# A change to a kernel

A Trainium2 kernel in Tile. Each change is traced through the code before it is run; then its result is given, and at the end why.

## The inputs

From the reference program:

~~~python
D_MODEL = 1024
BATCH = 1
SEQ = 1024
DEPTH = 1
N_META = 16
GLA_HEADS = 4
GLA_DK = D_MODEL // 2
GLA_DV = D_MODEL
GLA_DKH = GLA_DK // GLA_HEADS
GLA_DVH = GLA_DV // GLA_HEADS
GLA_RANK = 16
GATE_TAU = 16.0
CHUNK = 64
META_PAD = CHUNK - N_META
CONF_CH = D_MODEL
CONF_K = 31
D_FF = 2816
FFN_K = 3
IN_WIDTHS = (GLA_DK, GLA_DK, GLA_DV, GLA_DV, GLA_RANK, 2 * CONF_CH, D_MODEL, D_MODEL)
N_IN = sum(IN_WIDTHS)
RMS_EPS = 1e-6
LN_EPS = 1e-5
kernel_name = "gla_conformer_gated_hybrid_block"
_drawn_inputs = setup_inputs
def setup_inputs(seed: int = 0) -> dict:
    key = jax.random.key(seed)
    ks = jax.random.split(key, 24)
    nrm = lambda k, shape, s: jax.random.normal(k, shape, jnp.float32) * s
    return {
        "x": nrm(ks[0], (BATCH, SEQ, D_MODEL), 1.0),
        "meta_tokens": nrm(ks[1], (N_META, D_MODEL), 1.0),
        "norm_mix_g": 1.0 + nrm(ks[2], (DEPTH, D_MODEL), 0.02),
        "w_in": nrm(ks[3], (DEPTH, D_MODEL, N_IN), D_MODEL ** -0.5),
        "w_alpha_up": nrm(ks[4], (DEPTH, GLA_RANK, GLA_DK), GLA_RANK ** -0.5),
        "b_alpha": nrm(ks[5], (DEPTH, GLA_DK), 0.1),
        "gla_norm_g": 1.0 + nrm(ks[6], (DEPTH, GLA_DV), 0.02),
        "w_gla_o": nrm(ks[7], (DEPTH, GLA_DV, D_MODEL), GLA_DV ** -0.5),
        "conf_dw_w": nrm(ks[8], (DEPTH, CONF_K, CONF_CH), CONF_K ** -0.5),
        "conf_dw_b": nrm(ks[9], (DEPTH, CONF_CH), 0.02),
        "conf_ln_g": 1.0 + nrm(ks[10], (DEPTH, CONF_CH), 0.02),
        "conf_ln_b": nrm(ks[11], (DEPTH, CONF_CH), 0.02),
        "w_conf_o": nrm(ks[12], (DEPTH, CONF_CH, D_MODEL), CONF_CH ** -0.5),
        "w_out": nrm(ks[13], (DEPTH, D_MODEL, D_MODEL), D_MODEL ** -0.5),
        "norm_ffn_g": 1.0 + nrm(ks[14], (DEPTH, D_MODEL), 0.02),
        "w_up": nrm(ks[15], (DEPTH, D_MODEL, 2 * D_FF), D_MODEL ** -0.5),
        "ffn_dw_w": nrm(ks[16], (DEPTH, FFN_K, D_FF), FFN_K ** -0.5),
        "ffn_dw_b": nrm(ks[17], (DEPTH, D_FF), 0.02),
        "w_down": nrm(ks[18], (DEPTH, D_FF, D_MODEL), D_FF ** -0.5),
        "final_norm_g": 1.0 + nrm(ks[19], (D_MODEL,), 0.02),
    }
def setup_inputs(seed=0):
    import zlib
    import numpy as np
    out = dict(_drawn_inputs(seed))
    spreads = {}
    factors = {'norm_mix_g': 3.497,
     'b_alpha': 3.729,
     'gla_norm_g': 8.0,
     'conf_dw_b': 19.407,
     'conf_ln_g': 59.064,
     'conf_ln_b': 64.0,
     'norm_ffn_g': 12.124,
     'ffn_dw_b': 16.78,
     'final_norm_g': 8.046}
    for name, (base, spread) in spreads.items():
        noise = np.random.default_rng([zlib.crc32(name.encode()), seed]).standard_normal(out[name].shape)
        drawn = base * np.exp(spread * noise) if base else spread * noise
        out[name] = __import__('jax').numpy.asarray(drawn.astype(out[name].dtype))
    for name, factor in factors.items():
        out[name] = (out[name] * factor).astype(out[name].dtype)
    return out
~~~

## The kernel

This version passes the check below. Parts that the changes do not touch are left out, as marked.

~~~python
from collections import deque
from contextlib import ExitStack
import numpy as np
import concourse.bass as bass
import concourse.tile as tile
from concourse import mybir
from concourse.masks import make_identity
F32 = mybir.dt.float32
F32R = mybir.dt.float32r
U8 = mybir.dt.uint8
AF = mybir.ActivationFunctionType
ALU = mybir.AluOpType
P = 128
D = 1024
KT = D // P
SEQ = 1024
META = 16
L = SEQ + META
T0 = META - 2
LQ = L - T0
HEADS = 4
DVH = 256
CH = 128
NCH = SEQ // CH
TAU = 16.0
CONV_K = 31
DFF = 2816
FT = DFF // P
G = 2
RMS_EPS = 1e-6
LN_EPS = 1e-5
# ... lines 32 to 37 stand in the diff
PV = {}
_o = 0
for _n, _w in [("mix_g", KT), ("b_alpha", HEADS), ("gla_g", KT), ("dw_w", KT * CONV_K), ("dw_b", KT),
               ("ln_g", KT), ("ln_b", KT), ("ffn_g", KT), ("fdw_w", FT * 3), ("fdw_b", FT), ("fin_g", KT)]:
    PV[_n] = _o
    _o += _w
NPV = _o
def level_masks():
    m = np.zeros((P, len(FINE), CH), np.float32)
    j, i = np.arange(P)[:, None], np.arange(P)[None, :]
    for n, s in enumerate(FINE):
        m[:, n] = (j // (2 * s) == i // (2 * s)) & (j % (2 * s) < s) & (i % (2 * s) >= s)
    return m.reshape(P, -1)
def build(ctx, tc, xT, w_mix, w_o3, w_up, w_dn, w_au, pvec, masks, outT):
    nc = tc.nc
    V, S, PO, PE = nc.vector, nc.scalar, nc.gpsimd, nc.tensor
    cst = ctx.enter_context(tc.tile_pool(name="cst", bufs=1))
    slots = ctx.enter_context(tc.tile_pool(name="slots", bufs=35))
# ... lines 56 to 79 stand in the diff
    ident = cst.tile([P, P], F32, name="ident")
    make_identity(nc, ident)
    msk = cst.tile([P, len(FINE) * CH], U8, name="msk")
    Pt = cst.tile([P, SEQ], F32, name="Pt")
    PO.memset(Pt, 0.0)
    wau = cst.tile([P, 512], F32R, name="wau")
    nhalf = cst.tile([P, 16], F32, name="nhalf")
    V.memset(nhalf, -0.5)
    nba = cst.tile([P, HEADS], F32, name="nba")
    def pcol(name, i):
        return pv[:, PV[name] + i : PV[name] + i + 1]
    epsr = cst.tile([P, 1], F32, name="epsr")
    V.memset(epsr, RMS_EPS)
    epsl = cst.tile([P, 1], F32, name="epsl")
    V.memset(epsl, LN_EPS)
    def exp_ln_tables():
        tc.keep_in_program_order(S.preload_act_table_set("natural_log_exp_and_others"))
    def load_alpha(src):
        with tc.high_priority(offset=4000):
            raw = wraw.tile([P, 1024], F32, tag="raw", name="wr_a")
            hl = wspl.tile([P, 1024], F32R, tag="hi", name="wh_a")
            nc.sync.dma_start(raw, src)
            S.activation(hl, raw, AF.Copy)
# ... lines 103 to 118 stand in the diff
        if wlo is None:
            for k, (wk, (hi, lo)) in enumerate(pairs):
                PE.matmul(out, whi[:, wk], hi[:, c0:c1], start=k == 0, stop=False)
                PE.matmul(out, whi[:, wk], lo[:, c0:c1], start=False, stop=k == n - 1)
            return
        for k, (wk, (hi, lo)) in enumerate(pairs):
# ... lines 125 to 130 stand in the diff
        for c0, n in chunks:
            pt = psum()
            mm3(pt[:, :n], whi, wlo, pairs, (off + c0, off + c0 + n))
            evac(pt[:, :n], c0, n)
            tick()
    def blocks_by_chunk(items, act):
        ws = [next_w() for _ in items]
        for c in range(len(items[0][0])):
            for (whi, wlo), (chunks, off, evac) in zip(ws, items):
                c0, n = chunks[c]
                pairs = [(slice(k * P, (k + 1) * P), act[k]) for k in range(KT)]
                pt = psum()
                mm3(pt[:, :n], whi, wlo, pairs, (off + c0, off + c0 + n))
                evac(pt[:, :n], c0, n)
    def split(src, hi, lo, eng=None):
        S.activation(hi, src, AF.Copy)
        (eng or V).tensor_tensor(lo, src, hi.bitcast(F32), op=ALU.subtract)
    def rsqrt_from(pt, out, n, eps, tmp):
        ms, a, _ = tmp
        V.tensor_scalar(ms, pt, eps, None, op0=ALU.add)
        S.activation(a, ms, AF.Ln)
        S.activation(a, a, AF.Exp, scale=-0.5)
        V.tensor_tensor(out, a, a, op=ALU.mult)
        V.scalar_tensor_tensor(out, out, -0.5, ms, op0=ALU.mult, op1=ALU.mult)
        V.scalar_tensor_tensor(out, out, 1.5, a, op0=ALU.add, op1=ALU.mult)
    def chunk_tmps(n):
        return [tmp512()[:, :n] for i in range(2)] + [None]
    conv_q, gla_q, ln_q = deque(), deque(), deque()
    rate = {"conv": 0.0, "gla": 0.0, "ln": 0.0, "conv_due": 0.0, "gla_due": 0.0, "ln_due": 0.0}
    def step(q):
        while q:
            if next(q[0], None) is not None:
# ... lines 163 to 173 left out
    exp_ln_tables()
    xs = [slot(nm="x") for _ in range(KT)]
    u = [(slot(F32R, "uh"), slot(F32R, "ul")) for _ in range(KT)]
    for ci, (c0, n) in enumerate(CHUNKS_S):
        with tc.high_priority(offset=0 if ci else 20000):
            for k in range(KT):
                nc.sync.dma_start(xs[k][:, c0 : c0 + n], xT[k, :, c0 : c0 + n])
        if ci == 0:
            nc.scalar.dma_start(pv, pvec)
    wraw_a = slot(nm="wau")
    nc.scalar.dma_start(wraw_a[:, :512], w_au)
    S.activation(wau, wraw_a[:, :512], AF.Copy)
    V.tensor_tensor(wau[64:80, :], wraw_a[64:80, :512], wau[64:80, :].bitcast(F32), op=ALU.subtract)
    mraw = slot(nm="mraw")
    nc.scalar.dma_start(mraw[:, : len(FINE) * CH], masks)
    V.tensor_copy(msk, mraw[:, : len(FINE) * CH])
    V.tensor_scalar(nba, pv[:, PV["b_alpha"] : PV["b_alpha"] + HEADS], -1.0, None, op0=ALU.mult)
    for c0, n in CHUNKS_S:
        pt = psumg()
        for k in range(0, KT, 2):
            xa, xb = (xs[k + e][:, c0 : c0 + n] for e in range(2))
            sa, sb = tmp512(), tmp512()
            S.activation(sa[:, :n], xa, AF.Square)
            V.tensor_tensor(sb[:, :n], xb, xb, op=ALU.mult)
            V.tensor_tensor(sa[:, :n], sa[:, :n], sb[:, :n], op=ALU.add)
            PE.matmul(pt[:, :n], ones, sa[:, :n], start=(k == 0), stop=(k == KT - 2))
        rs = tmp512()
        rsqrt_from(pt[:, :n], rs[:, :n], n, RMS_EPS, chunk_tmps(n))
        for k in range(KT):
            xc = xs[k][:, c0 : c0 + n]
            V.scalar_tensor_tensor(xc, xc, pcol("mix_g", k), rs[:, :n], op0=ALU.mult, op1=ALU.mult)
            split(xc, u[k][0][:, c0 : c0 + n], u[k][1][:, c0 : c0 + n], PO if k % 2 else V)
    NB_A, NB_Q, NB_K, NB_V, NB_R, NB_C1, NB_C2, NB_G, NB_H = 0, 1, 5, 9, 17, 25, 33, 41, 49
    order = [NB_A]
    for h in range(HEADS):
        order += [NB_Q + h, NB_K + h, NB_V + 2 * h, NB_V + 2 * h + 1]
        for i in (2 * h, 2 * h + 1):
            order += [NB_C2 + i, NB_C1 + i]
        if h:
# ... lines 213 to 232 stand in the diff
    og_d = [dr.tile([P, LQ], F32, name=f"og_d{i}") for i in range(KT)]
    gg_d = [dr.tile([P, LQ], F32, name=f"gg_d{i}") for i in range(KT)]
    gc_d = [dr.tile([P, LQ], F32, name=f"gc_d{i}") for i in range(KT)]
    a_sb = slot(F32R, "a")
    def ev_a(pt, c0, n):
        sl = slice(c0, c0 + n)
        S.activation(a_sb[:, sl], pt, AF.Copy)
        V.tensor_tensor(a_sb[32:48, sl], pt[32:48], a_sb[32:48, sl].bitcast(F32), op=ALU.subtract)
    def copy_ev(dst, scale=1.0):
        return lambda pt, c0, n: S.activation(dst[:, c0 : c0 + n], pt, AF.Copy, scale=scale)
    q, k = slot(nm="q"), slot(nm="k")
    blocks_by_chunk([(CHUNKS_S, 0, ev_a), ([(max(a - T0, 0), n - (0 if a else T0)) for a, n in CHUNKS_S], T0,
                                           copy_ev(q, float(P) ** -0.5)), (CHUNKS_S, 0, copy_ev(k))], u)
    def log_alpha(h):
        r = slot(nm="r")
        l = slot(nm="l")
        nb = slot(nm="nb")
        for c0, n in CHUNKS_L:
            pt = psumg()
            PE.matmul(pt[:, :n], wau[:, h * P : (h + 1) * P], a_sb[:, c0 : c0 + n], start=True, stop=True)
            S.activation(r[:, c0 : c0 + n], pt[:, :n], AF.Relu, bias=nba[:, h : h + 1], scale=-1.0)
            S.activation(l[:, c0 : c0 + n], pt[:, :n], AF.Abs, bias=pcol("b_alpha", h))
        S.activation(l[:, :L], l[:, :L], AF.Exp, scale=-1.0)
        S.activation(l[:, :L], l[:, :L], AF.Ln, bias=1.0)
        for c0, n in [(0, META)] + [(META + i * CH, CH) for i in range(NCH)]:
            V.tensor_tensor_scan(nb[:, c0 : c0 + n], r[:, c0 : c0 + n], l[:, c0 : c0 + n], initial=0.0,
                                 op0=ALU.add, op1=ALU.add)
        return nb
    ysum = slot(nm="ysum")
    def conv(i, c):
        y = slot(nm="y")
        V.tensor_scalar(y[:, :LQ], c[:, 0:LQ], pcol("dw_w", i * CONV_K), pcol("dw_b", i), op0=ALU.mult, op1=ALU.add)
        yield 1
        for j in range(1, CONV_K):
            V.scalar_tensor_tensor(y[:, :LQ], c[:, j : j + LQ], pcol("dw_w", i * CONV_K + j), y[:, :LQ],
                                   op0=ALU.mult, op1=ALU.add)
            yield 1
        nc.sync.dma_start(y_d[i], y[:, :LQ])
        if i == 0:
            PO.tensor_copy(ysum[:, :LQ], y[:, :LQ])
        else:
            PO.tensor_tensor(ysum[:, :LQ], ysum[:, :LQ], y[:, :LQ], op=ALU.add)
        yield 1
    def c_pair(i):
        sg = slot(nm="sg")
        c = slot(nm="c")
        PO.memset(c[:, 0:META], 0.0)
        block(next_w(), u, CHUNKS_L, 0,
              lambda pt, c0, n: S.activation(sg[:, c0 : c0 + n], pt, AF.Sigmoid))
        block(next_w(), u, CHUNKS_L, 0,
              lambda pt, c0, n: V.tensor_tensor(c[:, META + c0 : META + c0 + n], pt, sg[:, c0 : c0 + n], op=ALU.mult))
        conv_q.append(conv(i, c))
    def gla(h, q, k, vt):
        nb = log_alpha(h)
        yield 1
        kx = k[:, META : META + SEQ]
        qx = q[:, 1 : 1 + SEQ]
        nx = nb[:, META : META + SEQ]
        np_ = nb[:, META - 1 : META - 1 + SEQ]
        vtok = [slot(nm="vt"), slot(nm="vt")]
        vmeta = small([16, DVH], "vmeta", bufs=1)
        pt = psumg()
# ... lines 295 to 352 left out
        def level(s):
# ... lines 354 to 357 left out
            E = slot(nm="E")
            Ev = E[:, :SEQ].rearrange("p (b t) -> p b t", t=2 * s)
            ref = nv[:, :, s - 1 : s].broadcast_to([P, SEQ // (2 * s), s])
            V.tensor_tensor(Ev[:, :, 0:s], ref, nv[:, :, 0:s], op=ALU.subtract)
            PO.tensor_tensor(Ev[:, :, s : 2 * s], pv_[:, :, s : 2 * s], ref, op=ALU.subtract)
            S.activation(E[:, :SEQ], E[:, :SEQ], AF.Exp, scale=-1.0 / TAU)
            V.tensor_tensor(Ev[:, :, 0:s], Ev[:, :, 0:s], kv[:, :, 0:s], op=ALU.mult)
            PO.tensor_tensor(Ev[:, :, s : 2 * s], Ev[:, :, s : 2 * s], qv[:, :, s : 2 * s], op=ALU.mult)
            return E
        Pc = Pt.rearrange("p (c t) -> p c t", t=CH)
        for s in BANDS:
            X = level(s)
            yield 1
            pt = psumg()
            w = NCH * s
            for c in range(NCH):
                for b in range(64 // s):
                    t0 = c * CH + 2 * s * b
                    PE.matmul(pt[2 * s * b : 2 * s * b + s, c * s : (c + 1) * s], X[:, t0 : t0 + s],
                              X[:, t0 + s : t0 + 2 * s], start=True, stop=True)
            for b in range(64 // s):
                p0 = 2 * s * b
                src = pt[p0 : p0 + s, :w].rearrange("p (c t) -> p c t", t=s)
                dst = Pc[p0 : p0 + s, :, p0 + s : p0 + 2 * s]
                if b % 2:
                    S.activation(dst, src, AF.Copy)
                else:
                    V.tensor_copy(dst, src)
            yield 1
        for n, s in enumerate(FINE):
            if s > 1:
                X = level(s)
                yield 1
# ... lines 391 to 393 left out
            for c4 in range(2):
                pt = psumg()
                for e in range(4):
                    sl = slice((c4 * 4 + e) * CH, (c4 * 4 + e + 1) * CH)
                    PE.matmul(pt[:, e * CH : (e + 1) * CH], lt[:, sl], rt[:, sl], start=True, stop=True)
                mk = msk[:, n * CH : (n + 1) * CH].rearrange("p (b t) -> p b t", t=2 * s)[:, :, s : 2 * s]
                for e in range(4):
                    sl = slice((c4 * 4 + e) * CH, (c4 * 4 + e + 1) * CH)
                    V.copy_predicated(
                        Pt[:, sl].rearrange("p (b t) -> p b t", t=2 * s)[:, :, s : 2 * s], mk,
                        pt[:, e * CH : (e + 1) * CH].rearrange("p (b t) -> p b t", t=2 * s)[:, :, s : 2 * s])
                yield 1
        o = [slot(nm="o"), slot(nm="o")]
        for c in range(NCH):
            op = psumg()
            PE.matmul(op[:, :DVH], qd[:, c * CH : (c + 1) * CH], st, start=True, stop=False)
            PE.matmul(op[:, :DVH], Pt[:, c * CH : (c + 1) * CH], vc(c), start=False, stop=True)
            kv_ps = psumg()
            PE.matmul(kv_ps[:, :DVH], kdT[:, c * CH : (c + 1) * CH], vc(c), start=True, stop=True)
            st2 = small([P, DVH], "st", bufs=3)
            V.scalar_tensor_tensor(st2, st, dec[:, c : c + 1], kv_ps[:, :DVH], op0=ALU.mult, op1=ALU.add)
            st = st2
            oc = o[c // 4][:, (c % 4) * DVH : (c % 4 + 1) * DVH]
            S.activation(oc, op[:, :DVH], AF.Copy)
            junk = small([P, DVH], "junk", bufs=1)
            S.activation(junk, op[:, :DVH], AF.Square, accum_out=ss[:, c : c + 1])
            yield 1
        om_ps = psumg()
        PE.matmul(om_ps[:2, :DVH], pms, vmeta, start=True, stop=False)
        PE.matmul(om_ps[:2, :DVH], qe, st, start=False, stop=True)
        om = small([2, DVH], "om", bufs=1)
        junk = small([P, DVH], "junk", bufs=1)
        S.activation(om, om_ps[:2, :DVH], AF.Copy)
        S.activation(junk[:2, :], om, AF.Square, accum_out=ss[:2, NCH : NCH + 1])
        rst = small([P, NCH + 1], "rst")
        V.tensor_scalar(rst, ss, 1.0 / DVH, RMS_EPS, op0=ALU.mult, op1=ALU.add)
        PO.tensor_tensor(rst, rst, nhalf[:, : NCH + 1], op=ALU.pow)
        for c in range(NCH):
            oc = o[c // 4][:, (c % 4) * DVH : (c % 4 + 1) * DVH]
            V.tensor_scalar(oc, oc, rst[:, c : c + 1], None, op0=ALU.mult)
        V.tensor_scalar(om, om, rst[:2, NCH : NCH + 1], None, op0=ALU.mult)
        yield 1
        for d in range(2):
            og = slot(nm="og")
            gcol = pcol("gla_g", 2 * h + d)
            pt = psumg()
            PE.transpose(pt[:, 0:2], om[:, d * P : (d + 1) * P], ident[:2, :2])
            S.activation(og[:, 0 : LQ : LQ - 1], pt[:, 0:2], AF.Copy, scale=gcol)
            for c4 in range(2):
                pt = psumg()
                for e in range(4):
                    PE.transpose(pt[:, e * P : (e + 1) * P], o[c4][:, e * DVH + d * P : e * DVH + (d + 1) * P], ident)
                S.activation(og[:, 1 + c4 * 512 : 1 + c4 * 512 + 512], pt, AF.Copy, scale=gcol)
            ogs[2 * h + d] = og
            yield 1
    ogs = {}
    def r_block(i):
        og = ogs.pop(i)
        sr = slot(nm="sr")
        def ev(pt, c0, n):
            sl = slice(c0, c0 + n)
            S.activation(sr[:, sl], pt, AF.Silu)
            PO.tensor_tensor(og[:, sl], og[:, sl], sr[:, sl], op=ALU.mult)
        block(next_w(), u, CHUNKS_Q, T0, ev)
        nc.sync.dma_start(og_d[i], og[:, :LQ])
    rate["conv"], rate["gla"] = 2.2, 1.4
    for h in range(HEADS):
        vt = [slot(nm="vT"), slot(nm="vT")]
        if h:
            q, k = slot(nm="q"), slot(nm="k")
            block(next_w(), u, CHUNKS_Q, T0, copy_ev(q, float(P) ** -0.5))
            block(next_w(), u, CHUNKS_L, 0, copy_ev(k))
        for d in range(2):
            block(next_w(), u, CHUNKS_L, 0, copy_ev(vt[d]))
# ... lines 468 to 473 left out
        gla_q.append(gla(h, q, k, vt))
    ys = [None] * KT
    def layer_norm():
        for i in range(KT):
            ys[i] = slot(nm="yr")
            nc.sync.dma_start(ys[i][:, :LQ], y_d[i])
        m = slot(nm="mean")
        for c0, n in CHUNKS_Q:
            pt = psumg()
            PE.matmul(pt[:, :n], ones, ysum[:, c0 : c0 + n], start=True, stop=True)
            S.activation(m[:, c0 : c0 + n], pt[:, :n], AF.Copy)
        yield 1
        sums = [slot(nm="s2a"), slot(nm="s2b")]
        for i in range(KT):
            V.tensor_tensor(ys[i][:, :LQ], ys[i][:, :LQ], m[:, :LQ], op=ALU.subtract)
            acc = sums[i % 2]
            if i < 2:
                S.activation(acc[:, :LQ], ys[i][:, :LQ], AF.Square)
            else:
                q2 = slot(nm="q2")
                S.activation(q2[:, :LQ], ys[i][:, :LQ], AF.Square)
                (V if i % 2 else PO).tensor_tensor(acc[:, :LQ], acc[:, :LQ], q2[:, :LQ], op=ALU.add)
            yield 1
        exp_ln_tables()
        for c0, n in CHUNKS_Q:
            pt = psumg()
            PE.matmul(pt[:, :n], ones, sums[0][:, c0 : c0 + n], start=True, stop=False)
            PE.matmul(pt[:, :n], ones, sums[1][:, c0 : c0 + n], start=False, stop=True)
            rsqrt_from(pt[:, :n], m[:, c0 : c0 + n], n, LN_EPS, chunk_tmps(n))
            yield 1
        for i in range(KT):
            V.tensor_tensor(ys[i][:, :LQ], ys[i][:, :LQ], m[:, :LQ], op=ALU.mult)
            S.activation(ys[i][:, :LQ], ys[i][:, :LQ], AF.Silu, bias=pcol("ln_b", i), scale=pcol("ln_g", i))
            yield 1
    def gate_block(dst):
        t = slot(nm="gate")
        block(next_w(), u, CHUNKS_Q, T0,
              lambda pt, c0, n: S.activation(t[:, c0 : c0 + n], pt, AF.Sigmoid))
        nc.sync.dma_start(dst, t[:, :LQ])
    def reload(src, nm):
        t = slot(nm=nm)
        nc.sync.dma_start(t[:, :LQ], src)
        return t
    def split_all(raws):
        out = [(slot(F32R, "sh"), slot(F32R, "sl")) for _ in raws]
        for c0, n in CHUNKS_Q:
            for raw, (hi, lo) in zip(raws, out):
                split(raw[:, c0 : c0 + n], hi[:, c0 : c0 + n], lo[:, c0 : c0 + n])
        return out
    for i in range(KT):
        gate_block(gg_d[i])
    drain(gla_q)
    for i in (6, 7):
        r_block(i)
    drain(conv_q)
    ln_q.append(layer_norm())
    rate["ln"] = 1.1
    for i in range(KT):
        if i == KT - 1:
            drain(ln_q)
            ogr = [reload(og_d[j], "ogr") for j in range(KT)]
        gate_block(gc_d[i])
    ogp = split_all(ogr)
    br = []
    for i in range(KT):
        gg = reload(gg_d[i], "gg")
        block(next_w(), ogp, CHUNKS_Q, 0,
# ... lines 541 to 667 stand in the diff
def kernel(**inputs):
    import concourse.bacc as bacc
    from concourse.bass_utils import run_bass_kernel_spmd
    a = {k: np.asarray(v) for k, v in inputs.items()}
    f = lambda n: a[n][0]
    xT = np.concatenate([a["meta_tokens"], a["x"][0]], axis=0).T.reshape(KT, P, L)
    w_in = f("w_in")
    wa = np.zeros((D, P), w_in.dtype)
    w_au = np.zeros((P, 512), w_in.dtype)
    for p in range(0, P, 32):
        wa[:, p : p + 16] = w_in[:, 3072:3088]
        w_au[p : p + 16] = f("w_alpha_up")
# ... lines 680 to 686 stand in the diff
        cols(f("norm_mix_g")), cols(f("b_alpha")), cols(f("gla_norm_g")), taps(f("conf_dw_w")), cols(f("conf_dw_b")),
        cols(f("conf_ln_g")), cols(f("conf_ln_b")), cols(f("norm_ffn_g")), taps(f("ffn_dw_w")), cols(f("ffn_dw_b")),
        cols(a["final_norm_g"])], axis=1)
    arrays = {"xT": xT, "w_mix": w_mix, "w_o3": w_o3, "w_up": w_up, "w_dn": w_dn, "w_au": w_au,
              "pvec": pvec, "masks": level_masks()}
    arrays = {k: np.ascontiguousarray(v) for k, v in arrays.items()}
    nc = bacc.Bacc("TRN2", target_bir_lowering=False, num_devices=1)
    args = [nc.dram_tensor(f"in_{k}", v.shape, mybir.dt.from_np(v.dtype), kind="ExternalInput").ap()
            for k, v in arrays.items()]
    outT = nc.dram_tensor("outT", (KT, P, SEQ), F32, kind="ExternalOutput").ap()
    with tile.TileContext(nc) as tc, ExitStack() as ctx:
        build(ctx, tc, *args, outT)
    r = run_bass_kernel_spmd(nc, [{f"in_{k}": v for k, v in arrays.items()}], core_ids=[0])
    got = np.asarray(r.results[0]["outT"])
    return np.ascontiguousarray(got.reshape(D, SEQ).T).reshape(1, SEQ, D)
~~~

## The check

Each version is built for the chip and then run in the instruction-level simulator with its race detector on. The run must end, and the outputs must be finite and agree with the reference within bounds. A version can fail by a data race, a semaphore race, a deadlock, NaN or inf, wrong values, a read of memory that it has not written, or a refusal by the build. The simulator fills memory that was never written with NaN and refuses most reads of bytes that still belong to an earlier tile. Tile gives a tile its slot at its first write; tiles of one tag take their slots in the order in which the code first writes them, while other ready work may be reordered; a deadlock over slots is found when the kernel is built.

## Change 1, to the kernel above

~~~diff
--- before.py
+++ after.py
@@ -32,6 +32,9 @@
 SLOT = 1056
 CHUNKS_S = [(0, 256), (256, 392), (648, 392)]
 CHUNKS_L = [(0, 348), (348, 346), (694, 346)]
+HT = 516
+QT = HT // 2
+CHUNKS_H = [(0, QT), (QT, QT), (HT, QT), (HT + QT, LQ - HT - QT)]
 CHUNKS_Q = [(0, 342), (342, 342), (684, 342)]
 BANDS = [64, 32, 16]
 FINE = [8, 4, 2, 1]
@@ -56,24 +59,34 @@
     wraw = ctx.enter_context(tc.tile_pool(name="wraw", bufs=2))
     wspl = ctx.enter_context(tc.tile_pool(name="wspl", bufs=3))
     sm = ctx.enter_context(tc.tile_pool(name="sm", bufs=2))
-    ps = ctx.enter_context(tc.tile_pool(name="ps", bufs=4, space=bass.MemoryType.PSUM))
-    psg = ctx.enter_context(tc.tile_pool(name="psg", bufs=4, space=bass.MemoryType.PSUM))
+    uid = [0]
+    banks = {}
+    def open_banks(**pools):
+        if "stack" in banks:
+            banks["stack"].close()
+        banks["stack"] = ExitStack()
+        for name, (bufs, width) in pools.items():
+            uid[0] += 1
+            pool = tc.tile_pool(name=f"{name}_{uid[0]}", bufs=bufs, space=bass.MemoryType.PSUM)
+            banks[name] = (banks["stack"].enter_context(pool), width)
     dr = ctx.enter_context(tc.tile_pool(name="dr", bufs=1, space=bass.MemoryType.DRAM))
-    uid = [0]
     def slot(dt=F32, nm="s"):
         uid[0] += 1
         return slots.tile([P, SLOT], dt, tag="slot", name=f"{nm}_{uid[0]}")
-    def psum(nm="mm"):
+    def bank(name):
         uid[0] += 1
-        return ps.tile([P, 512], F32, tag="mm", name=f"p{nm}_{uid[0]}")
-    def psumg(nm="g"):
-        uid[0] += 1
-        return psg.tile([P, 512], F32, tag="g", name=f"pg{nm}_{uid[0]}")
+        pool, width = banks[name]
+        return pool.tile([P, width], F32, tag=name, name=f"{name}_{uid[0]}")
+    def psum():
+        return bank("mm")
+    def psumg():
+        return bank("g")
+    open_banks(mm=(4, 512), g=(4, 512))
     def small(shape, tag, dt=F32, bufs=None):
         uid[0] += 1
         return sm.tile(shape, dt, tag=tag, name=f"{tag}_{uid[0]}", bufs=bufs)
     def tmp512():
-        return small([P, 512], "t512", bufs=6)
+        return small([P, 520], "t512", bufs=6)
     pv = cst.tile([P, NPV], F32, name="pv")
     ones = cst.tile([P, P], F32, name="ones")
     V.memset(ones, 1.0 / D)
@@ -103,16 +116,22 @@
             lo, full = (t.rearrange("p (k n) -> p k n", n=P)[:, :, 96:112] for t in (hl, raw))
             V.tensor_tensor(lo, full, lo.bitcast(F32), op=ALU.subtract)
         return hl, None
+    def load_raw(src):
+        uid[0] += 1
+        raw = wraw.tile([P, 1024], F32, tag="raw", name=f"wr_{uid[0]}")[:, : src.shape[-1]]
+        nc.sync.dma_start(raw, src)
+        return raw
+    def split_w(raw, eng=None):
+        uid[0] += 1
+        n = raw.shape[-1]
+        hi = wspl.tile([P, 1024], F32R, tag="hi", name=f"wh_{uid[0]}")[:, :n]
+        lo = wspl.tile([P, 1024], F32R, tag="lo", name=f"wl_{uid[0]}")[:, :n]
+        S.activation(hi, raw, AF.Copy)
+        (eng or V).tensor_tensor(lo, raw, hi.bitcast(F32), op=ALU.subtract)
+        return hi, lo
     def load_w(src, eng=None):
         with tc.high_priority(offset=4000):
-            uid[0] += 1
-            raw = wraw.tile([P, 1024], F32, tag="raw", name=f"wr_{uid[0]}")
-            hi = wspl.tile([P, 1024], F32R, tag="hi", name=f"wh_{uid[0]}")
-            lo = wspl.tile([P, 1024], F32R, tag="lo", name=f"wl_{uid[0]}")
-            nc.sync.dma_start(raw, src)
-            S.activation(hi, raw, AF.Copy)
-            (eng or V).tensor_tensor(lo, raw, hi.bitcast(F32), op=ALU.subtract)
-        return hi, lo
+            return split_w(load_raw(src), eng)
     def mm3(out, whi, wlo, pairs, cols, first=True, last=True):
         n = len(pairs)
         c0, c1 = cols
@@ -125,6 +144,10 @@
             PE.matmul(out, whi[:, wk], hi[:, c0:c1], start=first and k == 0, stop=False)
             PE.matmul(out, whi[:, wk], lo[:, c0:c1], start=False, stop=False)
             PE.matmul(out, wlo[:, wk], hi[:, c0:c1], start=False, stop=last and k == n - 1)
+    def operand(t, n=2 * HT, eng=None):
+        hi, lo = slot(F32R, "oph"), slot(F32R, "opl")
+        split(t[:, :n], hi[:, :n], lo[:, :n], eng)
+        return hi, lo
     def block(w, act, chunks, off, evac):
         whi, wlo = w
         pairs = [(slice(k * P, (k + 1) * P), act[k]) for k in range(KT)]
@@ -213,20 +236,15 @@
             order += [NB_R + 2 * h - 2, NB_R + 2 * h - 1]
     order += [NB_G + i for i in range(8)] + [NB_R + 6, NB_R + 7] + [NB_H + i for i in range(8)]
     seq = [w_mix[i] for i in order]
+    w_alpha = seq[0]
     seq += [w_o3[i] for i in range(16)]
-    seq += [w_o3[16 + i] for _ in range(3) for i in range(8)]
-    NG = FT // G
-    for g in range(NG):
-        for f in range(g * G, (g + 1) * G):
-            seq += [w_up[f], w_up[FT + f]]
-        if g:
-            seq += [w_dn[2 * (g - 1)], w_dn[2 * (g - 1) + 1]]
-    seq += [w_dn[2 * (NG - 1)], w_dn[2 * (NG - 1) + 1]]
+    seq += [w_o3[16 + i] for _ in range(2) for i in range(8)]
     wq = deque()
     wpos = [0]
     def next_w(ahead=1):
         while wpos[0] < len(seq) and len(wq) < ahead + 1:
-            wq.append(load_w(seq[wpos[0]], PO if wpos[0] < 51 else V) if wpos[0] else load_alpha(seq[0]))
+            src = seq[wpos[0]]
+            wq.append(load_alpha(src) if src is w_alpha else load_w(src, PO if wpos[0] < 51 else V))
             wpos[0] += 1
         return wq.popleft()
     y_d = [dr.tile([P, LQ], F32, name=f"y_d{i}") for i in range(KT)]
@@ -541,127 +559,239 @@
               lambda pt, c0, n: V.tensor_tensor(gg[:, c0 : c0 + n], pt, gg[:, c0 : c0 + n], op=ALU.mult))
         br.append(gg)
     cfp = split_all(ys)
-    mg = []
+    mg = [[], []]
     for i in range(KT):
         gc = reload(gc_d[i], "gc")
-        hi, lo = slot(F32R, "mh"), slot(F32R, "ml")
+        if i % 2 == 0:
+            for half in mg:
+                half.append((slot(F32R, "mh"), slot(F32R, "ml")))
         def ev(pt, c0, n):
             sl = slice(c0, c0 + n)
+            d0 = (i % 2) * HT + c0 % HT
+            hi, lo = mg[c0 // HT][i // 2]
             V.tensor_tensor(gc[:, sl], pt, gc[:, sl], op=ALU.mult)
             V.tensor_tensor(gc[:, sl], gc[:, sl], br[i][:, sl], op=ALU.add)
-            split(gc[:, sl], hi[:, sl], lo[:, sl])
-        block(next_w(), cfp, CHUNKS_Q, 0, ev)
-        mg.append((hi, lo))
-    h1 = [slot(nm="h1") for _ in range(KT)]
-    for i in range(KT):
-        nc.sync.dma_start(h1[i][:, :LQ], xT[i, :, T0:L])
-    u2 = mg
+            split(gc[:, sl], hi[:, d0 : d0 + n], lo[:, d0 : d0 + n])
+        block(next_w(), cfp, CHUNKS_H, 0, ev)
+    def pair_cols(t, c0, n):
+        return t[:, : 2 * HT].rearrange("p (k t) -> p k t", t=HT)[:, :, c0 : c0 + n]
+    h1_d = [dr.tile([P, LQ], F32, name=f"h1_d{i}") for i in range(KT)]
+    un = [[], []]
     exp_ln_tables()
-    for c0, n in CHUNKS_Q:
-        sl = slice(c0, c0 + n)
-        sacc = tmp512()
+    def normalise(hf, hh, chunks, sums):
+        width = chunks[-1][0] + chunks[-1][1]
+        un[hf] = [slot(nm="un") for _ in range(KT // 2)]
+        rs = tmp512()
+        for (c0, n), sq in zip(chunks, sums):
+            pt = psumg()[:, :n]
+            PE.matmul(pt, ones, sq[:, :n], start=True, stop=True)
+            rsqrt_from(pt, rs[:, c0 : c0 + n], n, RMS_EPS, chunk_tmps(n))
+        for j in (2, 3, 0, 1):
+            if width < HT:
+                V.memset(pair_cols(un[hf][j], width, HT - width), 0.0)
+            for e in range(2):
+                V.scalar_tensor_tensor(pair_cols(un[hf][j], 0, width)[:, e], pair_cols(hh[j], 0, width)[:, e],
+                                       pcol("ffn_g", 2 * j + e), rs[:, :width], op0=ALU.mult, op1=ALU.mult)
+    due = None
+    for hf in range(2):
+        hh = [slot(nm="hh") for _ in range(KT // 2)]
+        width = min(HT, LQ - hf * HT)
         for i in range(KT):
-            def ev(pt, c0, n):
-                V.tensor_tensor(h1[i][:, sl], pt, h1[i][:, sl], op=ALU.add)
+            nc.sync.dma_start(pair_cols(hh[i // 2], 0, width)[:, i % 2], xT[i, :, T0 + hf * HT : T0 + hf * HT + width])
+        chunks = [(c0 - hf * HT, n) for c0, n in CHUNKS_H[2 * hf : 2 * hf + 2]]
+        sums = [tmp512() for _ in chunks]
+        for i in range(KT):
+            whi, wlo = next_w()
+            for c, (c0, n) in enumerate(chunks):
+                pt = psum()[:, :n]
+                for k in range(KT):
+                    a0 = (k % 2) * HT + c0
+                    mm3(pt, whi, wlo, [(slice(k * P, (k + 1) * P), mg[hf][k // 2])], (a0, a0 + n), k == 0, k == KT - 1)
+                h = pair_cols(hh[i // 2], c0, n)[:, i % 2]
+                V.tensor_tensor(h, pt, h, op=ALU.add)
                 if i == 0:
-                    S.activation(sacc[:, :n], h1[i][:, sl], AF.Square)
+                    S.activation(sums[c][:, :n], h, AF.Square)
                 else:
                     sq = tmp512()
-                    S.activation(sq[:, :n], h1[i][:, sl], AF.Square)
-                    PO.tensor_tensor(sacc[:, :n], sacc[:, :n], sq[:, :n], op=ALU.add)
-            block(next_w(), mg, [(c0, n)], 0, ev)
-        pt = psumg()
-        PE.matmul(pt[:, :n], ones, sacc[:, :n], start=True, stop=True)
-        rs = tmp512()
-        rsqrt_from(pt[:, :n], rs[:, :n], n, RMS_EPS, chunk_tmps(n))
-        for i in range(KT):
-            t = tmp512()
-            V.scalar_tensor_tensor(t[:, :n], h1[i][:, sl], pcol("ffn_g", i), rs[:, :n], op0=ALU.mult, op1=ALU.mult)
-            split(t[:, :n], u2[i][0][:, sl], u2[i][1][:, sl], PO if i % 2 else V)
-    acts = {}
-    def up(f):
+                    S.activation(sq[:, :n], h, AF.Square)
+                    (V if i == KT - 1 else PO).tensor_tensor(sums[c][:, :n], sums[c][:, :n], sq[:, :n], op=ALU.add)
+            nc.sync.dma_start(h1_d[i][:, hf * HT : hf * HT + width], pair_cols(hh[i // 2], 0, width)[:, i % 2])
+            if hf and i == 1:
+                normalise(*due)
+                B11, B21 = ([operand(t) for t in un[0][a : a + 2]] for a in (0, 2))
+        due = (hf, hh, chunks, sums)
+    normalise(*due)
+    w = slice(0, 2 * HT)
+    B22 = [operand(t) for t in un[1][2:]]
+    T = {1: [], 2: [], 3: [], 4: []}
+    for j in range(2):
+        V.tensor_tensor(un[0][j][:, w], un[1][j][:, w], un[0][j][:, w], op=ALU.subtract)
+        T[1].append(operand(un[0][j]))
+    for j in range(2):
+        V.tensor_tensor(un[0][j][:, w], un[1][2 + j][:, w], un[0][j][:, w], op=ALU.subtract)
+        (PO if j else V).tensor_tensor(un[1][j][:, w], un[1][2 + j][:, w], un[1][j][:, w], op=ALU.subtract)
+        T[3].append(operand(un[1][j], eng=PO))
+    for j in range(2):
+        T[2].append(operand(un[0][j]))
+        V.tensor_tensor(un[0][2 + j][:, w], un[0][2 + j][:, w], un[0][j][:, w], op=ALU.subtract)
+        T[4].append(operand(un[0][2 + j], eng=PO))
+    open_banks(prod=(4, 1024))
+    act_d = [dr.tile([P, SEQ], F32, name=f"act_d{f}") for f in range(FT)]
+    def unit_weights(f):
+        with tc.high_priority(offset=4000):
+            r1, r2 = load_raw(w_up[f]), load_raw(w_up[FT + f])
+            a11, a12, a21, a22 = r1[:, :512], r1[:, 512:], r2[:, :512], r2[:, 512:]
+            sb = slot(nm="sw")
+            s1, s2, s3, s4 = Pt[:, 512:], Pt[:, :512], sb[:, :512], sb[:, 512:1024]
+            PO.tensor_tensor(s1, a21, a22, op=ALU.add)
+            PO.tensor_tensor(s2, s1, a11, op=ALU.subtract)
+            V.tensor_tensor(s3, a11, a21, op=ALU.subtract)
+            V.tensor_tensor(s4, a12, s2, op=ALU.subtract)
+            w1 = split_w(r1)
+            w21 = split_w(Pt)
+            w34 = split_w(sb[:, :1024], PO)
+            w2 = split_w(a22)
+        return w1, w21, w34, w2
+    def product(w, c0, op):
+        pt = bank("prod")
+        whi, wlo = w
+        for q in range(2):
+            for k in range(4):
+                hi, lo = op[k // 2]
+                a0 = (k % 2) * HT + q * QT
+                mm3(pt[:, q * 512 : q * 512 + QT], whi, wlo, [(slice(c0 + k * P, c0 + (k + 1) * P), (hi, lo))],
+                    (a0, a0 + QT), k == 0, k == 3)
+        return pt.rearrange("p (q t) -> p q t", t=512)[:, :, :QT]
+    def halves(t):
+        return t.rearrange("p (q t) -> p q t", t=QT)
+    def unit_head(ws):
+        p1 = halves(tmp512()[:, :HT])
         a = slot(nm="fa")
-        bt = slot(nm="fb") if f == 0 else None
-        if f == 0:
-            blocks_by_chunk([(CHUNKS_Q, 0, copy_ev(a)),
-                             ([(0, 340), (340, 342), (682, 342)], 2, copy_ev(bt))], u2)
+        S.activation(p1, product(ws[0], 0, B11), AF.Copy)
+        V.tensor_tensor(halves(a[:, :HT]), product(ws[0], 512, B21), p1, op=ALU.add)
+        return p1, a
+    def unit(f, ws, head):
+        w1, w21, w34, w2 = ws
+        t2, t3, t4 = (halves(tmp512()[:, :HT]) for _ in range(3))
+        b = slot(nm="fb")
+        if head:
+            p1, a = head
+            p3 = product(w34, 512, B22)
+            p5 = product(w21, 512, T[1])
+            p7 = product(w34, 0, T[3])
+            V.tensor_tensor(t2, product(w21, 0, T[2]), p1, op=ALU.add)
         else:
-            block(next_w(), u2, CHUNKS_Q, 0, copy_ev(a))
+            p1 = halves(tmp512()[:, :HT])
+            a = slot(nm="fa")
+            S.activation(p1, product(w1, 0, B11), AF.Copy)
+            V.tensor_tensor(t2, product(w21, 0, T[2]), p1, op=ALU.add)
+            V.tensor_tensor(halves(a[:, :HT]), product(w1, 512, B21), p1, op=ALU.add)
+            p5 = product(w21, 512, T[1])
+            p3 = p7 = None
+        a1, b0, b1 = (halves(t[:, c : c + HT]) for t, c in ((a, HT), (b, 0), (b, HT)))
+        V.tensor_tensor(t4, p5, t2, op=ALU.add)
+        V.tensor_tensor(t3, p7 if head else product(w34, 0, T[3]), t2, op=ALU.add)
+        V.tensor_tensor(b1, p5, t3, op=ALU.add)
+        V.tensor_tensor(a1, p3 if head else product(w34, 512, B22), t4, op=ALU.add)
+        V.tensor_tensor(b0, product(w2, 0, T[4]), t3, op=ALU.add)
         y = slot(nm="fy")
         V.tensor_scalar(y[:, :SEQ], a[:, 0:SEQ], pcol("fdw_w", 3 * f), pcol("fdw_b", f), op0=ALU.mult, op1=ALU.add)
         for j in (1, 2):
             V.scalar_tensor_tensor(y[:, :SEQ], a[:, j : j + SEQ], pcol("fdw_w", 3 * f + j), y[:, :SEQ],
                                    op0=ALU.mult, op1=ALU.add)
         S.activation(y[:, :SEQ], y[:, :SEQ], AF.Silu)
-        hi, lo = slot(F32R, "fh"), slot(F32R, "fl")
-        def ev(pt, c0, n):
-            sl = slice(c0, c0 + n)
-            V.tensor_tensor(y[:, sl], pt, y[:, sl], op=ALU.mult)
-            split(y[:, sl], hi[:, sl], lo[:, sl], PO)
-        if f == 0:
-            ev(bt[:, :SEQ], 0, SEQ)
-        else:
-            block(next_w(), u2, [(0, 512), (512, 512)], 2, ev)
-        acts[f] = (hi, lo)
-    def down_tile(g, w, n, c0, cn):
-        whi, wlo = w
-        pt = psum()
-        pairs = [(slice(e * 512 + n * P, e * 512 + (n + 1) * P), acts[g * G + e]) for e in range(G)]
-        mm3(pt[:, :cn], whi, wlo, pairs, (c0, c0 + cn))
-        return pt[:, :cn]
-    def down(g):
-        for hf in range(2):
-            w = next_w()
-            for n in range(4):
-                i = hf * 4 + n
-                for c0 in (0, 512):
-                    pt = down_tile(g, w, n, c0, 512)
-                    sl = slice(2 + c0, 2 + c0 + 512)
-                    V.tensor_tensor(h1[i][:, sl], pt, h1[i][:, sl], op=ALU.add)
-    def down_last(g):
-        ws = [next_w(1), next_w(0)]
-        exp_ln_tables()
-        on_pool = (2, 5)
-        def finish(c0, cn, sl, pt):
-            rs = tmp512()[:, :cn]
-            rsqrt_from(pt, rs, cn, RMS_EPS, chunk_tmps(cn))
-            yield 1
-            for m in range(KT):
-                if m in on_pool:
-                    PO.tensor_tensor(h1[m][:, sl], h1[m][:, sl], rs, op=ALU.mult)
-                else:
-                    V.scalar_tensor_tensor(h1[m][:, sl], h1[m][:, sl], pcol("fin_g", m), rs,
-                                           op0=ALU.mult, op1=ALU.mult)
-                (nc.sync if m % 2 else nc.scalar).dma_start(outT[m, :, c0 : c0 + cn], h1[m][:, sl])
-                yield 1
-        due = iter(())
-        for c0, cn in [(0, 512), (512, 256), (768, 256)]:
-            sl = slice(2 + c0, 2 + c0 + cn)
-            stat = psumg()[:, :cn]
-            for i in range(KT):
-                pt = down_tile(g, ws[i // 4], i % 4, c0, cn)
-                V.tensor_tensor(h1[i][:, sl], pt, h1[i][:, sl], op=ALU.add)
-                sq = tmp512()[:, :cn]
-                S.activation(sq, h1[i][:, sl], AF.Square)
-                if i in on_pool:
-                    S.activation(h1[i][:, sl], h1[i][:, sl], AF.Copy, scale=pcol("fin_g", i))
-                if i in (0, 2, 4):
-                    sq0 = sq
-                else:
-                    if i in (1, 3, 5):
-                        V.tensor_tensor(sq, sq, sq0, op=ALU.add)
-                    PE.matmul(stat, ones, sq, start=(i == 1), stop=(i == KT - 1))
-            for _ in due:
-                pass
-            due = finish(c0, cn, sl, stat)
+        V.tensor_tensor(y[:, :SEQ], y[:, :SEQ], b[:, 2 : 2 + SEQ], op=ALU.mult)
+        nc.sync.dma_start(act_d[f], y[:, :SEQ])
+    ws = [unit_weights(0), unit_weights(1)]
+    heads = [unit_head(w) for w in ws]
+    for f in range(FT):
+        if 1 <= f < FT - 1:
+            ws.append(unit_weights(f + 1))
+        unit(f, ws.pop(0), heads.pop(0) if heads else None)
+    open_banks(mm=(4, 512), g=(4, 512))
+    on_pool = (2, 5)
+    pieces = [(0, 8), (8, 16), (16, FT)]
+    groups = [(0, 1), (2, 3), (4, 5), (6,), (7,)]
+    seq[:] = [w_dn[n][:, a * P : b * P] for _ in range(2) for ns in groups for a, b in pieces for n in ns]
+    wpos[0] = len(order)
+    seq[:0] = [None] * len(order)
+    def load_acts(hf):
+        out = []
+        for j in range(FT // 2):
+            raw = slot(nm="ar")
+            for e in range(2):
+                nc.sync.dma_start(raw[:, e * 512 : (e + 1) * 512], act_d[2 * j + e][:, hf * 512 : (hf + 1) * 512])
+            out.append(operand(raw, 1024))
+        return out
+    def finish(hf, c0, cn, h2, pt):
+        rs = tmp512()[:, :cn]
+        rsqrt_from(pt, rs, cn, RMS_EPS, chunk_tmps(cn))
+        yield 1
+        for m in range(KT):
+            h = h2[m // 2][:, (m % 2) * 512 + c0 : (m % 2) * 512 + c0 + cn]
+            if m in on_pool:
+                PO.tensor_tensor(h, h, rs, op=ALU.mult)
+            else:
+                V.scalar_tensor_tensor(h, h, pcol("fin_g", m), rs, op0=ALU.mult, op1=ALU.mult)
+            (nc.sync if m % 2 else nc.scalar).dma_start(outT[m, :, hf * 512 + c0 : hf * 512 + c0 + cn], h)
+            yield 1
+    due = iter(())
+    for hf in range(2):
+        acts = load_acts(hf)
+        h2 = [slot(nm="h2") for _ in range(KT // 2)]
+        chunks = [(0, 256), (256, 256)] if hf else [(0, 512)]
+        stats = [psumg()[:, :cn] for _, cn in chunks]
+        odd = [None] * len(chunks)
+        def column(n):
+            return h2[n // 2][:, (n % 2) * 512 : (n % 2) * 512 + 512]
+        def rows(pt, n, piece, w, c0, cn):
+            for f in range(*pieces[piece]):
+                a0 = (f % 2) * 512 + c0
+                mm3(pt, w[0], w[1], [(slice(f % 8 * P, (f % 8 + 1) * P), acts[f // 2])], (a0, a0 + cn),
+                    f == 0, f == FT - 1)
+        def collect(pt, n, c0, cn):
+            h = column(n)
+            V.tensor_tensor(h[:, c0 : c0 + cn], pt, h[:, c0 : c0 + cn], op=ALU.add)
+            for c, (s0, sn) in enumerate(chunks):
+                if c0 <= s0 and s0 + sn <= c0 + cn:
+                    sq = tmp512()[:, :sn]
+                    S.activation(sq, h[:, s0 : s0 + sn], AF.Square)
+                    if n in (0, 2, 4):
+                        odd[c] = sq
+                    else:
+                        if n < 6:
+                            V.tensor_tensor(sq, sq, odd[c], op=ALU.add)
+                        PE.matmul(stats[c], ones, sq, start=n == 1, stop=n == KT - 1)
+            if n in on_pool:
+                S.activation(h, h, AF.Copy, scale=pcol("fin_g", n))
+        for ns in groups:
+            for n in ns:
+                nc.sync.dma_start(column(n), h1_d[n][:, 2 + hf * 512 : 2 + (hf + 1) * 512])
+            if ns == (KT - 1,):
+                ws = [next_w(2) for _ in pieces]
+                for ci, (c0, cn) in enumerate(chunks):
+                    pt = psum()[:, :cn]
+                    for piece in range(len(pieces)):
+                        rows(pt, KT - 1, piece, ws[piece], c0, cn)
+                    collect(pt, KT - 1, c0, cn)
+                    if ci + 1 < len(chunks):
+                        for _ in finish(hf, c0, cn, h2, stats[ci]):
+                            pass
+            else:
+                pts = [psum() for _ in ns]
+                for piece in range(len(pieces)):
+                    for pt, n in zip(pts, ns):
+                        rows(pt, n, piece, next_w(2), 0, 512)
+                for pt, n in zip(pts, ns):
+                    collect(pt, n, 0, 512)
+            for _ in range(3 * len(ns)):
+                next(due, None)
         for _ in due:
             pass
-    for g in range(NG):
-        for f in range(g * G, (g + 1) * G):
-            up(f)
-        if g:
-            down(g - 1)
-    down_last(NG - 1)
+        due = finish(hf, *chunks[-1], h2, stats[-1])
+    for _ in due:
+        pass
+    banks["stack"].close()
 def blocks(w):
     k, n = w.shape
     return w.reshape(k // P, P, n // P, P).transpose(2, 1, 0, 3).reshape(n // P, P, k)
@@ -680,7 +810,7 @@
     w_mix = blocks(np.concatenate([wa, w_in[:, :3072], w_in[:, 3088:]], axis=1))
     w_o3 = np.concatenate([blocks(f("w_gla_o")), blocks(f("w_conf_o")), blocks(f("w_out"))], axis=0)
     w_up = blocks(f("w_up"))
-    w_dn = f("w_down").reshape(FT // G, G, P, 2, 512).transpose(0, 3, 2, 1, 4).reshape(2 * FT // G, P, G * 512)
+    w_dn = blocks(f("w_down"))
     cols = lambda v: v.reshape(-1, P).T
     taps = lambda w: w.T.reshape(-1, P, w.shape[0]).transpose(1, 0, 2).reshape(P, -1)
     pvec = np.concatenate([
~~~

### Trace

1. Hunk list.
- Constants: HT=516, QT=258; CHUNKS_H = (0,258),(258,258),(516,258),(774,252), with LQ=1026.
- PSUM pools move behind `open_banks`; tags become "mm", "g", "prod". `tmp512` widens from 512 to 520 columns.
- `load_w` splits into `load_raw` and `split_w`, still on tags "raw", "hi", "lo". `operand` is new (two "slot" tiles).
- `seq` drops the up and down weights; `w_alpha` names the first entry.
- The merge writes `mg` as two halves, two k blocks per tile. The w_out stage runs per half, with `h1_d` in DRAM and `normalise`.
- The up stage becomes a seven-product scheme (`unit_weights`, `unit_head`, `unit`) on "prod" PSUM tiles, with `Pt` reused as scratch. The down stage reads `act_d` back.
- Host: `w_dn = blocks(f("w_down"))`.

2. PSUM geometry. `open_banks(prod=(4, 1024))`: a tile is 4096 B per partition, two banks; four tiles fill all eight. `pt[:, q * 512 : q * 512 + QT]` places q=0 and q=1 in different banks, each output 1032 B. Each group's first matmul has `k == 0` as start, so one group's clear cannot reach the other, since the Trainium skill's PSUM page bounds the cleared region to one bank. Closing and reopening the pools depends on builder behaviour not printed.

3. SBUF space. The growth is 6 × 32 = 192 B. Printed parts: slots 35 × 4224 = 147840; raw 2 × 4096 = 8192; hi and lo 6 × 4096 = 24576; constants about 9.4 KB; t512 6 × 2080 = 12480; other printed small tiles about 6.3 KB. That is about 208.8 KB against about 212,800 B, but the small tiles of lines 295 to 352 are left out, so the total cannot be formed. Unresolved, with small growth.

4. Slot tag at the merge. Is 35 enough? At i=6: `cfp` 16, `br[6]` and `br[7]` 2, `mg` 16, and `gc` 1, making 35. The `gc` of i=7 is first written after i=6's `mg` tiles and waits only for the `gc` of i=6, freed by its `split`. It fits exactly.

5. w_out stage. For hf=0, i=0, k=7: a0 = 516 + c0, pair `mg[0][3]`; the merge put block 7 at d0 = 516 + c0 % 516 in that pair. They agree. In hf=1 the widths are 258 and 252, so width=510; `V.memset(pair_cols(un[hf][j], width, HT - width), 0.0)` fills columns 510 to 515 before `operand` reads them. When B11 and B21 are split, `mg[0]` is free: 8 (`mg[1]`) + 4 + 4 + 4 + 8 = 28 slots.

6. Algebra of the seven products. With A1 = `w_up[f]`, A2 = `w_up[FT + f]`: S1=A21+A22, S2=S1−A11, S3=A11−A21, S4=A12−S2. T1=B12−B11, T2=B22−T1, T3=B22−B12, and `un[0][2 + j]` becomes B21−T2, the negated usual T4. Then `b0` = t3 + A22·T4 has the right sign. `w21` holds S2 in columns 0–511 and S1 above; `product(w21, 512, T[1])` is S1·T1 and `product(w21, 0, T[2])` is S2·T2. `w34` holds S3 then S4, used with T3 and B22. a1 = P1+P6+P5+P3 and b1 = P1+P6+P7+P5 are correct. Each addition has one PSUM operand.

7. Slots around the units: B and T operands 12 + 16 = 28; two `sb`, two `a`, one `b`, one `y` bring 34. That fits 35.

8. Weight slots. The pool line stands unchanged: `wspl = ctx.enter_context(tc.tile_pool(name="wspl", bufs=3))`. Does `unit_weights` fit three "hi" slots? One call makes four tiles: `w1 = split_w(r1)`, `w21 = split_w(Pt)`, `w34 = split_w(sb[:, :1024], PO)`, `w2 = split_w(a22)`. Each takes a whole [P, 1024] tile, whatever the slice.
The start code is
`ws = [unit_weights(0), unit_weights(1)]` and `heads = [unit_head(w) for w in ws]`.
First-write order on "hi": w1_0, w21_0, w34_0, w2_0, w1_1, w21_1, and so on; "lo" is the same.
- w1_0, w21_0, w34_0 take the three slots.
- w2_0 needs a freed slot. `unit_head(ws[0])` is the only reader of w1_0, since `unit(0, ...)` with a head skips w1. After its two products w1_0 frees and w2_0 takes that slot.
- The slots now hold w21_0, w34_0, w2_0. w1_1 needs one of them to free.
- All three are read only in `unit(0, ...)`: `product(w34, 512, B22)`, `product(w21, 512, T[1])`, `product(w34, 0, T[3])`, `product(w21, 0, T[2])`, `product(w2, 0, T[4])`.

9. Could unit 0's products run ahead of head 1 and break this? In code order, tag "prod" is first written by head 0 (two tiles), head 1 (two tiles), then unit 0's p3. Tiles of one tag are first written in code order, so p3 of unit 0 cannot be written before head 1's P1. Head 1's P1 is `product(ws[0], 0, B11)` with w1_1 as weights, which has no slot. So w1_1 waits for unit 0's products, they wait for head 1's tiles, and those wait for w1_1. Tag "t512" adds a second tie: head 1's `p1` is first written before unit 0's `t2`. `high_priority` frees no slot, and w2_0 precedes w1_1 in its tag. The cycle has no way out.

10. Does steady state share it? For f=2 the call `unit_weights(3)` precedes `unit(2, ...)` in the code, but without heads no product needs unit 3's weights before unit 2's finish; w2_2 follows when w1_2 frees after P1 and P2. Only the two-head start closes the loop.

11. Down stage, briefly. `seq` gets 57 leading None entries and `wpos[0] = len(order)` = 57, so no None is loaded; `wq` is empty, as w_o3's 16 and then 16 entries match 8 + 8 + 16 calls. Pieces 8, 8, 6 agree with `f % 8`. `next_w(2)` keeps three weight pairs, which fits three slots. `acts` 22, old `h2` 4, new `h2` 4, one raw: 31 slots.

12. Weighing. Arithmetic, shapes and PSUM layout trace as correct. The one certain fault is the slot cycle of steps 8 and 9, found while the kernel is built and so met before any simulated value. Pool reopening and SBUF space stay as small doubts of a different kind. The forecast is a deadlock over the "hi"/"lo" slots at the second head.

Verdict before the run: it deadlocks (chance of passing: 7 in 100).

### Result

The version deadlocked.

~~~text
DeadlockException: Deadlock detected!
Tile wh_1132_10363 (needed by I-10365, InstActivation from kernel.py::129) is waiting for a slot of tag 'hi' of pool 'wspl' (bufs=3); all of that tag's slots are held by wh_1126_10342, wh_1127_10346, wh_1128_10350.
Tile wr_1154_10629 (needed by I-10630, InstDMACopy from kernel.py::122) is waiting for a slot of tag 'raw' of pool 'wraw' (bufs=2); all of that tag's slots are held by wr_1129_10354, wr_1130_10356.
If the tiles on a line above must be live at the same time, raise bufs= for their tag or give some of them another tag.
  line 827, in kernel: with tile.TileContext(nc) as tc, ExitStack() as ctx:
~~~

## Trying a fix

Steps 8 and 9 found this: wh_1132 is w1_1, and holders wh_1126, wh_1127, wh_1128 are w21_0, w34_0, w2_0; wr_1154, unit 2's load, is stuck behind it. Only w1_1 needs a place outside "hi"/"lo"; a fourth buffer adds 8192 B, likely too much.

~~~diff
--- before.py
+++ after.py
@@ -648,5 +648,5 @@
             V.tensor_tensor(s3, a11, a21, op=ALU.subtract)
             V.tensor_tensor(s4, a12, s2, op=ALU.subtract)
-            w1 = split_w(r1)
+            w1 = operand(r1, 1024) if f == 1 else split_w(r1)
             w21 = split_w(Pt)
             w34 = split_w(sb[:, :1024], PO)
~~~

Unit 1's first weights take two "slot" tiles, so head 1 no longer waits for unit 0. At the start 28 operands, two sb, two weight tiles and two a make 34; b makes 35, and y can reuse the freed first sb. Head 0's matmuls do not need a, so w2_0 still gets its buffer. The tight slot count and values not yet simulated remain the risks; a pass is likely. Chance of passing: 83 in 100.

The patched version passed the check.

The run confirms that w1_1's place in "hi"/"lo" was the fault: with `operand(r1, 1024) if f == 1` all else passes unchanged, though not run on a chip. The patch cures it, keeping both heads and the seven products. It takes two more "slot" tiles at the start. The 35 counted before the run is an upper bound: b is first written after p7, whose weights are split from the first sb, so that sb can be free before b and y need slots. Starting with one head instead would also break the cycle, losing head 1's early start; no run tested that.

## Why change 1 failed

The rule comes from the message and the code: a tag's slots go out in first-write order, so while a tile waits, at least one of the held slots must have all its remaining readers able to run without that tile.

Before the change, `blocks_by_chunk` held the weights of at most three items at once, as many as 'hi' and 'lo' each have slots, and the products that freed them needed no later weights.

On a chip. The build stops while the instructions are being ordered, so no program exists and nothing reaches a chip.

The trace in hindsight. Steps 8 and 9 decided it, and they hold.

Two details elsewhere are loose. In step 4 the `gc` of i=7 does not wait only for the `gc` of i=6: the slot of `br[6]` frees too, after the last add and so before the last `split`. In step 11 `next_w(2)` keeps three weight pairs only where each pair is used as it is popped; `ws = [next_w(2) for _ in pieces]` holds three and, for `hf` = 0, queues two more, which wait for slots without closing a loop.



Step 3 rests on lines left out, so its total stays unformed; the patched version changes no pool and passes, which settles that the space suffices. Step 10's steady order, four tiles over three slots, stands in the patched version and builds there. Pool reopening, the product algebra and the down stage are likewise kept by the patched version, which passed.

To carry over. When a change prepares tiles for several work items before the first item's consumers run, write out the first-write order for each tag. For each tile that must wait, check that at least one of the held slots has all its remaining readers able to run without that tile, counting the order of the other tags too.
